# A change to a kernel

A Trainium2 kernel in raw Bass. Each change is traced through the code before it is run; then its result is given, and at the end why.

## The inputs

From the reference program:

~~~python
D_MODEL = 1024
BATCH = 1
SEQ = 256
DEPTH = 1
GRID_W = 64
ATTN_HEADS = 8
HEAD_DIM = 64
ATTN_WIDTH = ATTN_HEADS * HEAD_DIM
WIN_ROWS = 8
WIN_COLS = 16
Q_COLS = 16
BAND_COLS = 2 * WIN_COLS
CONV_WIDTH = D_MODEL - ATTN_WIDTH
CONV_K = 31
IN_WIDTH = 3 * ATTN_WIDTH + 2 * CONV_WIDTH
N_EXPERTS = 16
EC_CAPACITY_FACTOR = 2
EXPERT_FF = 2048
NORM_EPS = 1e-6
CTX_LEN = 256
N_ADA = 6
DIFF_HEADS = 8
DIFF_DH = 64
Q_W = 2 * DIFF_HEADS * DIFF_DH
K_W = 2 * DIFF_HEADS * DIFF_DH
V_W = DIFF_HEADS * 2 * DIFF_DH
ATTN_OUT = V_W
Q_BLK = 128
ROPE_BASE = 10000.0
SGU_CHUNK = 128
SGU_GROUPS = 8
SGU_W = 1024
SGU_GROUP_W = SGU_W // SGU_GROUPS
Z_W = 2 * SGU_W
GATE_W = 2 * D_MODEL
IN_W = Q_W + K_W + V_W + Z_W + GATE_W
PEER_HEADS = 8
PEER_N_KEYS = 128
PEER_N_EXPERTS = PEER_N_KEYS * PEER_N_KEYS
PEER_TOPK = 16
PEER_PK_DIM = 128
PEER_Q_DIM = 2 * PEER_PK_DIM
PEER_BLK = 128
RMS_EPS = 1e-6
_drawn_inputs = setup_inputs
def setup_inputs(seed=0):
    out = dict(first_inputs(seed))
    for name, value in second_inputs(seed + 1).items():
        if name != "x":
            out[name + "_2"] = value
    return out
def setup_inputs(seed=0):
    import zlib
    import numpy as np
    out = dict(_drawn_inputs(seed))
    spreads = {}
    factors = {'rpb': 3.313,
     'conv_ln_g': 3.01,
     'conv_ln_b': 3.164,
     'attn_out_g': 3.298,
     'conv_out_g': 3.202,
     'norm2_g': 4.326,
     'g_pre_mix_2': 6.353,
     'g_post_mix_2': 7.188,
     'g_pre_ffn_2': 2.728,
     'g_post_ffn_2': 8.0,
     'b_gate_2': 8.0,
     'lambda_q1_2': 4.053,
     'lambda_k1_2': 2.784,
     'lambda_q2_2': 8.0,
     'lambda_k2_2': 8.0,
     'subln_g_2': 8.0,
     'sgu_ln_g_2': 8.0,
     'sgu_ln_b_2': 8.0,
     'sgu_b_2': 8.0}
    for name, (base, spread) in spreads.items():
        noise = np.random.default_rng([zlib.crc32(name.encode()), seed]).standard_normal(out[name].shape)
        drawn = base * np.exp(spread * noise) if base else spread * noise
        out[name] = __import__('jax').numpy.asarray(drawn.astype(out[name].dtype))
    for name, factor in factors.items():
        out[name] = (out[name] * factor).astype(out[name].dtype)
    return out
~~~

## The kernel

This version passes the check below. Parts that the changes do not touch are left out, as marked.

~~~python
import concourse.bass as bass
import concourse.mybir as mybir
import numpy as np
F32 = mybir.dt.float32
U32 = mybir.dt.uint32
ALU = mybir.AluOpType
ACT = mybir.ActivationFunctionType
AX = mybir.AxisListType.X
MULT, ADD, SUB, MAX, EQ = ALU.mult, ALU.add, ALU.subtract, ALU.max, ALU.is_equal
NS = 6
SLOT = 4096
NARENA = 25904
PACK = [
# ... lines 14 to 36 left out
    def hit(self, owner, kind, *key, also=(), by=1):
        assert self.owner.setdefault(kind, owner) == owner, kind
        self.n[kind] = self.n.get(kind, 0) + by
        for name in ((kind, *key), *also):
            if self.dry:
                assert name not in self.value, name
                self.value[name] = kind, self.n[kind]
            else:
                assert self.value[name] == (kind, self.n[kind]), name
        return self.sem(kind), by
# ... lines 47 to 49 left out
    def wait_ge(self, *event):
        if event and not self.ev.dry:
            kind, n = self.ev.value[event]
            if self.seen.get(kind, 0) < n:
                self.eng.wait_ge(self.ev.sem(kind), n)
                self.seen[kind] = n
    def hit(self, *event, also=(), by=1):
        return self.ev.hit(self.own, *event, also=also, by=by)
    def step(self, ins):
        self.n += 1
        ins.then_inc(self.ev.sem(self.own), 1)
    def wait_step(self):
        if self.seen.get(self.own, 0) < self.n:
            self.eng.wait_ge(self.ev.sem(self.own), self.n)
            self.seen[self.own] = self.n
# ... lines 65 to 75 left out
        self.ids, self.n, self.last = list(range(8)), 0, {}
    def use(self, *group, at=None):
        b = at
        if at is None:
            b = self.ids[self.n % len(self.ids)]
            self.n += 1
        before = self.last.get(b, ())
        self.last[b] = group
        self.of[group] = b
        return b, before
    def at(self, *group):
        return self.of.get(group, 0)
def build(nc, D, out):
    from contextlib import ExitStack
    ctx = ExitStack()
    with ctx:
        PK = ctx.enter_context(nc.sbuf_tensor("PK", [128, NPACK], F32))
        AR = ctx.enter_context(nc.sbuf_tensor("AR", [128, NARENA + NS * SLOT], F32))
        PS = ctx.enter_context(nc.psum_tensor("PS", [128, 8, 512], F32))
        ev = Events(lambda name: ctx.enter_context(nc.semaphore(name)))
        banks = Banks()
        def pk(name):
            o, n = OFF[name]
            return PK[:, o:o + n]
        def ar(off, *shape):
            n = 1
            for s in shape:
                n *= s
            t = AR[:, off:off + n]
            if len(shape) == 2:
                return t.rearrange("p (a b) -> p a b", a=shape[0])
            if len(shape) == 3:
                return t.rearrange("p (a b c) -> p a b c", a=shape[0], b=shape[1])
            return t
        ident, ones = pk("ident"), pk("ones")
# ... lines 111 to 116 left out
        X, XN, HT, MOD, SM = ar(0, 2, 1024), ar(2048, 2, 1024), ar(4096, 8, 256), ar(6144, 48, 2), ar(6240, 208)
        W0 = 6448
        taken = [0]
        def small(n):
            taken[0] += n
            assert taken[0] <= 208
            return SM[:, taken[0] - n:taken[0]]
        ss1, ssc, ssa, ss2, lm, ss3, ss4 = small(2), small(2), small(2), small(2), small(4), small(2), small(2)
        COL = small(64).rearrange("p (q j) -> p q j", q=8)
# ... lines 126 to 131 stand in the diff
        o += 3072 + 1144
        DW, SQ, S1, PT = ar(o, 4, 256), ar(o + 1024, 4, 256), ar(o + 2048, 4, 2, 256), ar(o + 4096, 2, 2, 256)
        AT, MT = ar(o + 5120, 2, 512), ar(o + 6144, 8, 256)
        MR, SCP = ar(NARENA - 1280, 1024), ar(NARENA - 256, 8, 32)
        TMPR, MX, LS, BIAS = ar(o + 9472, 256), ar(o + 9728, 32), ar(o + 9760, 16), ar(o + 9776, 8, 512)
        JQ = S1[:, :, :, :].rearrange("p r a k -> p r (a k)")
        KCT, VC = ar(W0, 8, 256), ar(W0 + 2048, 2, 1024)
        o = W0 + 4096
        LATER, OH = ar(o, 8, 384), ar(o + 4096, 2, 512)
        FIRST = ar(NARENA - 1280, 8, 128)
# ... lines 142 to 150 stand in the diff
        LG, AFT, TV, TI, TF = ar(o, 2, 16), ar(o + 32, 2, 256), ar(o + 544, 32), ar(o + 576, 32).bitcast(U32), ar(o + 608, 32)
        CR, BD, REP, msk = ar(o + 640, 512), ar(SPARE + 4096, 16, 32), ar(o + 1152, 2, 4, 32), ar(o + 1472, 2)
        HCT, CX = ar(o + 1536, 8, 256), ar(o + 3584, 2, 1024)
# ... lines 154 to 159 left out
        YB, BG, BU, BH, BE = [0, 1, 2, 3], 4, 5, 6, 7
        BB = BU
# ... lines 162 to 167 left out
        DM, PAIRSUM, OYT = pk("wr").rearrange("p (x d) -> p x d", x=16), pk("wr"), HT
# ... lines 169 to 177 left out
        same32, fold, PART = pk("same32"), cw[:, 0:64].rearrange("p (m t) -> p m t", m=2), ar(o + 10240, 4, 512)
        BV, EI = ar(o + 6144, 16, 16), ar(o + 6400, 16, 16).bitcast(U32)
        DOT, WT, GT, SMX = ar(o + 6656, 16, 16), ar(o + 6912, 16, 16), ar(o + 8192, 16, 16), ar(o + 8448, 16, 4)
# ... lines 181 to 183 left out
        PAIRS = ["q", "k", "v", "z0", "z2", "ga", "gs"]
        QX2 = QX.rearrange("p a h t -> p a (h t)")
        INTO = {"q": QX2, "k": Y, "v": VX, "z0": U, "z2": VV, "ga": GA, "gs": TMPG}
        def part_of(m, a, n):
            return INTO[m][:, a, n * 512:(n + 1) * 512]
        P6, SA, SB, SA0, SA1, S50, S51 = range(15, 22)
# ... lines 190 to 192 left out
        IN = {}
        def weight(name, n):
            return D[name][n].rearrange("p (j n) -> p j n", j=8)
        def mixer_order():
# ... lines 197 to 255 left out
            for n in range(257):
# ... lines 257 to 274 left out
                if n == 253:
                    todo.append(("part", 1))
            assert not late
            return todo
# ... lines 279 to 286 stand in the diff
            free = {o + 21504: ("zn", 1)}
            for i, event in ((2, ("wq", 0, 0)), (0, ("w_bs", 0, 1)), (1, ("w_bs", 1, 1))):
                free.update({k: ("used", *event) for k in halves[i]})
# ... lines 290 to 306 left out
        def tensor(pe, w):
            banks.start()
            def turn(by, tag, src, strided, a, *after, second=None):
# ... lines 310 to 579 left out
            for e in range(16):
                for name, bk in (("gate", BG), ("upw", BU)):
                    _, before = banks.use("silu" if bk == BG else "hid", e, at=bk)
                    w.wait_ge(*before)
                    for c in range(4):
# ... lines 585 to 605 left out
                        x.then_inc(*w.hit("mm", *key, also=[("used", *key)]))
# ... lines 607 to 620 left out
            def down(dc, i, blk):
                q = QUADS[dc][i]
                key = ("down", dc, q, blk)
                b = BH + i % 2
                if blk == 0:
                    _, before = banks.use("eo", dc, q, at=b)
# ... lines 627 to 717 stand in the diff
                b, before = banks.use("kq", x, n, a)
                w.wait_ge(*before)
# ... lines 720 to 724 left out
            def rest(m, a):
                key = ("w_in2", m, a if m in ("z0", "ga", "gs") else 0)
                to = [banks.use("joined", m, n, a) for n in range(2)]
                r = PAIRS.index(m)
                w.wait_ge("biasb")
                for n in range(2):
# ... lines 731 to 733 left out
                    pe.matmul(PS[:, b, :], same32[p, r:r + 1].broadcast_to([32, 128]), BIASB[p, :], start=True, stop=False)
                w.wait_ge("in", *key)
# ... lines 736 to 743 stand in the diff
                    b, before = banks.use("zmix", a, q)
                    w.wait_ge(*before)
# ... lines 746 to 890 left out
        def vector(v, w):
# ... lines 892 to 961 left out
                        v.tensor_scalar(AT[:, a, h * 64:(h + 1) * 64], PS[:, banks.at("at", h, 1), a * 64:(a + 1) * 64],
                                        LS[:, 2 * h + a:2 * h + a + 1], None, MULT).then_inc(*w.hit("at", h, a))
# ... lines 964 to 995 left out
                v.scalar_tensor_tensor(x, PS[:, banks.at("x1", q, n, a), :], scale[:, a:a + 1], x, MULT, ADD).then_inc(
                    *w.hit("x1", q, n, a))
# ... lines 998 to 1061 left out
            for part, lo, hi in ((0, 0, 4), (1, 4, 16)):
                v.tensor_tensor(BD[0:16, lo:hi, :], TF[0:16, :].unsqueeze(1).broadcast_to([16, hi - lo, 32]),
                                ident[0:16, lo:hi].unsqueeze(2).broadcast_to([16, hi - lo, 32]), MULT).then_inc(*w.hit("bd", part))
            def picked(part, lo, hi):
                w.wait_ge("mm", "oh", part)
                for a in range(2):
                    v.tensor_scalar(OH[:, a, lo:hi], PS[:, banks.at("oh", part, 1), 0:hi - lo], pk("iota_p")[:, a:a + 1], None, EQ).then_inc(
                        *w.hit("oh", part, a))
            picked(0, 0, 128)
            v.tensor_copy(REP[0:16, 0, :, :], TF[0:16, :].unsqueeze(1).broadcast_to([16, 4, 32])).then_inc(*w.hit("rep", 0))
            v.tensor_copy(REP[0:16, 1, :, :], TV[0:16, :].unsqueeze(1).broadcast_to([16, 4, 32])).then_inc(*w.hit("rep", 1))
            for c in range(4):
                w.wait_ge("mr_row", 5 if c > 1 else 4)
                w.wait_ge("mm", "xs", c)
                v.tensor_tensor(FIRST[:, 2 * c:2 * c + 2, :], PS[:, YB[c], 0:256].rearrange("p (j t) -> p j t", j=2),
                                pk("g2")[:, 2 * c:2 * c + 2].unsqueeze(2).broadcast_to([128, 2, 128]), MULT).then_inc(*w.hit("xs", c))
                if c == 0:
                    picked(1, 128, 512)
            w.wait_ge("mm", "ig")
            for g in range(4):
# ... lines 1082 to 1090 stand in the diff
                for k, m, i, gain in ((0, 8, 0, "gpre"), (1, 8, 1, "gpre"), (2, 32, 0, "gpf")):
                    w.step(v.tensor_scalar(COL[:, k, :], MOD[:, m:m + 8, i], 1.0, None, ADD))
                    w.wait_step()
# ... lines 1094 to 1098 left out
                v.tensor_copy(COL[:, 7, :], MOD[:, 24:32, 0]).then_inc(*w.hit("col"))
# ... lines 1100 to 1114 left out
            for e in range(16):
                r = e % 2
                w.wait_ge("silu", e)
                w.wait_ge("mm", "upw", e, 3)
# ... lines 1119 to 1123 left out
                if e < 4:
                    j = 2 * e
                    w.wait_ge("mm", "xsv", j)
                    v.tensor_scalar(LATER[:, j, :], PS[:, banks.at("xsv", j), 0:384], pk("g2")[:, j:j + 1], None, MULT).then_inc(
# ... lines 1128 to 1134 left out
            w.wait_ge("in", "final_g")
            w.wait_ge("mm", "upw", 15, 3)
            for q in range(4):
# ... lines 1138 to 1206 stand in the diff
                w.step(v.tensor_tensor(ss3, ss3, ss3a, ADD))
                w.wait_step()
                rstd1("x3", ss3, ss3, 1, 1e-6)
                rstd2("x3", ss3)
                w.wait_ge("rstd", "x3")
                for i in range(2):
                    v.tensor_scalar(X[:, i, :], XG[:, i, :], ss3[:, i:i + 1], None, MULT).then_inc(*w.hit("x3", i))
            def rest(m, a):
# ... lines 1215 to 1221 stand in the diff
                r = a
                src = part_of(x, a, n)
                w.wait_ge("joined", x, n, a)
                if (x, n) != ("k", 0):
                    w.wait_ge("mm", "kq", *{("k", 1): ("k", 0), ("q", 0): ("k", 1), ("q", 1): ("q", 0)}[x, n], a)
                w.wait_ge("mm", "moved", "h3", 1)
# ... lines 1228 to 1238 left out
            def zn1():
                for a in range(2):
                    m = smv[:, 2 * a:2 * a + 1]
                    w.wait_ge("z", "z2", 1, a)
# ... lines 1243 to 1470 left out
        def scalar(act, w):
# ... lines 1472 to 1568 left out
            for a in range(2):
                i = act.activation(LG[:, a, :], PS[:, banks.at("lg"), a * 16:(a + 1) * 16], ACT.Exp, scale=ss2[:, a:a + 1],
                                   bias=lm[:, 2 + a:3 + a], accum_out=lm[:, a:a + 1])
# ... lines 1572 to 1584 left out
            for e in range(16):
# ... lines 1586 to 1592 left out
                act.activation(SG, PS[:, BG, :], ACT.Silu).then_inc(*w.hit("silu", e))
# ... lines 1594 to 1597 left out
                if e < 4:
                    j = 2 * e + 1
                    w.wait_ge("mm", "xsa", j)
                    act.activation(LATER[:, j, :], PS[:, banks.at("xsa", j), 0:384], ACT.Copy, scale=pk("g2")[:, j:j + 1]).then_inc(
                        *w.hit("xsa", j))
                w.wait_ge("mm", "hdt", e)
                act.copy(HDT[e].rearrange("p a b -> p (a b)"), PS[:, BH, :]).then_inc(*w.hit("hdt", e))
                if e == 1:
                    w.wait_ge("lamdot")
                    act.activation(lam[:, 0:2], lam[:, 0:2], ACT.Exp).then_inc(*w.hit("lamexp"))
                    w.wait_ge("in", "ctx")
                    for a in range(2):
# ... lines 1610 to 1650 stand in the diff
                    i = act.activation(HT[:, j, a * 128:(a + 1) * 128], PS[:, banks.at("moved", tag, a, 1), (j - 4) * 128:(j - 3) * 128],
                                       ACT.Identity, scale=scale[:, j:j + 1], bias=bias[:, j:j + 1])
# ... lines 1653 to 1664 stand in the diff
                if m in ("q", "k", "v"):
                    return
                for n in range(2):
# ... lines 1668 to 1674 left out
            def rope(x, n, a):
                dst = KX[:, 4 * n:4 * n + 4, a * 128:(a + 1) * 128] if x == "k" else QX[:, a, 4 * n:4 * n + 4, :]
                w.wait_ge("mm", "kq", x, n, a)
                w.wait_ge("x3", 1)
                act.copy(dst, PS[:, banks.at("kq", x, n, a), :].rearrange("p (j t) -> p j t", j=4)).then_inc(*w.hit("kq", x, n, a))
            def zn1():
                for a in range(2):
                    w.wait_ge("zc", a)
                    act.activation(Y[:, a, :], VV[:, a, :], ACT.Square, accum_out=smv[:, 4 + a:5 + a]).then_inc(*w.hit("sumsq", "zv", a))
# ... lines 1684 to 1686 left out
            def att_exp(ix):
                for q in range(2):
# ... lines 1689 to 1691 left out
                    act.activation(PP[:, ix % 2, q, :], PS[:, banks.at("exp", ix, q), :], ACT.Exp, bias=DM[:, ix, 2 + q:3 + q], scale=0.125,
                                   accum_out=LSUM[:, 2 * ix + q:2 * ix + q + 1]).then_inc(*w.hit("exp", ix, q))
# ... lines 1694 to 1758 left out
            def part(a):
# ... lines 1760 to 1762 left out
            def leave(a):
# ... lines 1764 to 1766 left out
                for m in range(2):
                    w.wait_ge("mm", "leave", a, m)
                    act.activation(QP[a][:, 4 * m:4 * m + 4, :].rearrange("p a t -> p (a t)"), PS[:, banks.at("leave", a, m), :], ACT.Square,
                                   accum_out=SMX[:, a, 2 + m:3 + m]).then_inc(*w.hit("sumsq", "out", a, m))
# ... lines 1771 to 1779 left out
        def gpsimd(pool, w):
            pool.memset(UP, 0.0).then_inc(*w.hit("up0"))
            pool.memset(SCP, 0.0).then_inc(*w.hit("scp0"))
            def ada_rows(p):
                for half in range(2):
                    w.wait_ge("mr", p, half)
                    for i in range(2):
                        r = 64 * half + 8 * p + 4 * i
                        pool.dma_start(CR[r:r + 4, :], row_buffer(p, half)[i::32, :]).then_inc(
# ... lines 1789 to 1794 stand in the diff
            def row(ix, k):
                off, free = ROWS[ix, k]
# ... lines 1797 to 1804 left out
        def sync(sp, w):
            user, turn, ids = {}, [0], [list(range(NS))]
            def load(slot, key, src, *shape, count=None):
                n = 1
                for s in shape:
                    n *= s
                dst = AR[:, place[slot]:place[slot] + n]
                if len(shape) == 2:
                    dst = dst.rearrange("p (a b) -> p a b", a=shape[0])
                elif len(shape) == 3:
                    dst = dst.rearrange("p (a b c) -> p a b c", a=shape[0], b=shape[1])
                IN[key] = dst
                if slot in user:
                    w.wait_ge("used", *user[slot])
                own = COUNT.get(slot, slot) if count is None else count
                sp.dma_start(dst, src).then_inc(*w.hit(f"slot{own}", *key, also=[("in", *key)], by=16))
                user[slot] = key
            def ring(key, src, *shape):
                slot = ids[0][turn[0] % len(ids[0])]
                turn[0] += 1
                load(slot, key, src, *shape)
# ... lines 1826 to 1828 left out
            def ahead(key, src, *shape):
                load(next(first), key, src, *shape)
# ... lines 1831 to 1853 left out
            w.wait_ge("sumsq", "attn", 1)
            load(NS + 6, ("upw", 0, 3), columns("upw", 0, 3), 2, 2048)
            ahead(("gate", 0, 2), columns("gate", 0, 2), 2, 2048)
            w.wait_ge("mm", "x1", 0, 1, 1)
# ... lines 1858 to 1864 left out
            for e in range(1, 16):
# ... lines 1866 to 1872 left out
                elif 4 <= e < 8:
                    if e == 4:
                        w.wait_ge("mm", "xsa", 7)
# ... lines 1876 to 1914 stand in the diff
                elif stage == "take" and x[0] == 0:
                    for n in range(2):
# ... lines 1917 to 1948 left out
        def _(eng):
            sync(nc.sync, Waits(eng, ev, "sp"))
        @block.tensor
        def _(eng):
# ... lines 1953 to 1969 left out
def host(inp):
# ... lines 1971 to 2008 left out
    arrays = {"pk": np.ascontiguousarray(np.concatenate([parts[n] for n, _ in PACK], 1))}
# ... lines 2010 to 2016 left out
    bias = flatb[:, idx]
# ... lines 2018 to 2021 left out
    for n in ("w_in", "w_ada_2"):
        arrays[n] = chunks(g[n][0], True)
# ... lines 2024 to 2033 stand in the diff
        gate[2 * n:2 * n + 2, 5] = g["b_gate_2"][0][n * 512:(n + 1) * 512]
        gate[2 * n:2 * n + 2, 6] = g["b_gate_2"][0][1024 + n * 512:1536 + n * 512]
# ... lines 2036 to 2039 left out
def kernel(**inputs):
# ... lines 2041 to 2043 left out
    arrays = host(inputs)
    D = {k: nc.dram_tensor(f"in_{k}", a.shape, mybir.dt.from_np(a.dtype), kind="ExternalInput").ap() for k, a in arrays.items()}
# ... lines 2046 to 2049 left out
~~~

## The check

Each version is built for the chip and then run in the instruction-level simulator with its race detector on. The run must end, and the outputs must be finite and agree with the reference within bounds. A version can fail by a data race, a semaphore race, a deadlock, NaN or inf, wrong values, a read of memory that it has not written, or a refusal by the build. The simulator fills memory that was never written with NaN and refuses most reads of bytes that still belong to an earlier tile. The race detector takes semaphore waits and drains, with what follows from them, as order. Queue order serves between TensorE's matmuls and transposes, except in the row-tile case below; on another engine it does not order a compute instruction's write after an earlier compute instruction's read, whatever the distance. It also counts as data races, when nothing orders them, two engines on one PSUM bank and 32-partition quadrant, reads included; two matmuls from different row tiles of one tiling mode into one bank and quadrant; and two Pool instructions in which different Q7 cores both read or both write the same 16 partitions, the cores being counted from each operand's start partition. A wait on an engine's compute instruction covers its earlier compute instructions. Most reads of SBUF or PSUM bytes last written under another tensor's name are refused, padding included.

## Change 1, to the kernel above

~~~diff
--- before.py
+++ after.py
@@ -126,6 +126,7 @@
         lam, ssx, smv, ss2b = small(4), small(2), small(8), small(1)
         LSUM, SSO, sub8, ssy, ss5, ss6, s8 = small(32), small(16), small(8), small(4), small(2), small(2), small(4)
         IGQ, ss3a, ss4a, s8a = small(8).rearrange("p (q k) -> p q k", q=2), small(2), small(2), small(2)
+        SQ3, SQ4 = small(6).rearrange("p (a q) -> p a q", a=2), small(6).rearrange("p (a q) -> p a q", a=2)
         lamc = lam[:, 2:3]
         o = W0
         QT, KT, VT, UP = ar(o, 4, 256), ar(o + 1024, 4, 256), ar(o + 2048, 2, 512), ar(o + 3072, 4, 286)
@@ -142,9 +143,9 @@
         XS = [(FIRST if e < 4 else LATER)[:, :, 32 * (e % 4 if e < 4 else e - 4):][:, :, 0:32] for e in range(16)]
         PLACES = [o, o + 5120, 4096]
         SG, HID = ar(o + 6144, 512), ar(o + 6656, 512)
-        GEQ, SHZ, BGT = ar(3072, 4, 256), ar(2048, 4, 63), ar(2304, 512)
+        GEQ, SHZ, BGT = ar(3072, 4, 256), ar(2048, 6, 63), ar(2432, 512)
         HDT = [ar(o + (16384, 18432, 12288, 14336)[e // 4] + e % 4 * 512, 4, 128) for e in range(16)]
-        JUNK, BIASB, EO = ar(o + 20480, 512), ar(o + 20992, 512), ar(o + 22528, 2, 512)
+        JUNK, BIASB, EO = ar(o + 20480, 2, 256), ar(o + 20992, 512), ar(o + 22528, 2, 256)
         XG = ar(o, 2, 1024)
         o += 7680
         SPARE = o + 1536
@@ -279,8 +280,41 @@
         ORDER = mixer_order()
         HEADS = [tuple(x) for stage, *x in ORDER if stage == "qm"]
         RING = [5, 2, 3, 4]
-        QUADS = [[0, 1, 2, 3], [2, 3, 0, 1]]
-        AHEAD = [(m, n) for m in ("k", "q", "v", "z2", "z0", "ga", "gs") for n in range(2)]
+        QUADS = [[0, 1, 2, 3]] * 3 + [[2, 3, 0, 1]]
+        AHEAD = [[]] + [[(m, q) for m in ("k", "q", "v", "z2", "z0")] for q in range(3)]
+        AHEAD[3] += [(m, q) for m in ("ga", "gs") for q in range(3)]
+        FIRST_PART, LAST_PART = AHEAD[1][0], AHEAD[3][-1]
+        def expert_order():
+            todo, pre = [], 0
+            for dc in range(4):
+                pieces = [(m, n, q) for m, q in AHEAD[dc] for n in range(2)]
+                total, done = len(pieces), 0
+                for b in range(16):
+                    if dc < 3:
+                        upto = total * (b - 2) // 13 if b > 2 else 0
+                    else:
+                        upto = (10 * (b - 2) // 5 if b < 8 else 10 + 12 * (b - 7) // 8) if b > 2 else 0
+                    here = pieces[done:upto]
+                    news = [(m, q) for m, n, q in here if n == 0]
+                    if dc < 3:
+                        for x in news:
+                            todo.append(("pre", pre, *x))
+                            pre += 1
+                    todo.append(("down", dc, *divmod(b, 4)))
+                    if dc == 3:
+                        for x in news:
+                            todo.append(("pre", pre, *x))
+                            pre += 1
+                    if b % 4 == 0 and b + dc:
+                        todo.append(("spread", *divmod(4 * dc + b // 4 - 1, 4)))
+                    if b == 2 and dc:
+                        todo.append(("turn", dc - 1))
+                    todo += [("piece", *x) for x in here]
+                    done = upto
+                assert done == total
+            todo += [("bias",), ("spread", 3, 3), ("biasb",)]
+            return todo
+        PHASE = expert_order()
         ROWS = {}
         def row_places():
             halves = [[NARENA + i * SLOT, NARENA + i * SLOT + 2048] for i in RING]
@@ -627,91 +661,83 @@
                     w.wait_ge(*before)
                     w.wait_ge("hdt", 4 * q + 3)
                 w.wait_ge("in", *key)
-                fq, sh = divmod(blk, 2)
-                for s2 in range(2):
+                for sh in range(4):
                     for g in range(4):
-                        x = pe.matmul(PS[32 * g:32 * g + 32, b, :], HDT[4 * q + g][:, 2 * sh + s2, fq * 32:(fq + 1) * 32], IN[key][:, g, s2, :],
-                                      start=(blk == 0 and s2 == 0), stop=(blk == 7 and s2 == 1), skip_group_check=True)
-                x.then_inc(*w.hit("mm", *key, also=[("used", *key)] + [("mm", "eo", dc, q)] * (blk == 7)))
+                        x = pe.matmul(PS[32 * g:32 * g + 32, b, 0:256], HDT[4 * q + g][:, sh, blk * 32:(blk + 1) * 32], IN[key][:, g, sh, :],
+                                      start=(blk == 0 and sh == 0), stop=(blk == 3 and sh == 3), skip_group_check=True)
+                x.then_inc(*w.hit("mm", *key, also=[("used", *key)] + [("mm", "eo", dc, q)] * (blk == 3)))
             def spread(dc, i):
                 q = QUADS[dc][i]
+                y = YB[2 + dc % 2]
+                if i == 0:
+                    _, before = banks.use("x2", dc, 1, at=y)
+                    w.wait_ge(*before)
                 w.wait_ge("geq", q)
                 w.wait_ge("eo", dc, q)
                 for a in range(2):
-                    y = YB[2 * dc + a]
-                    if i == 0:
-                        _, before = banks.use("x2", dc, a, at=y)
-                        w.wait_ge(*before)
-                    x = pe.matmul(PS[:, y, :], GEQ[:, q, a * 128:(a + 1) * 128], EO[:, i % 2, :], start=(i == 0), stop=(i == 3),
-                                  skip_group_check=True)
-                    if i == 3 and a == 0:
-                        x.then_inc(*w.hit("mm", "y", dc, a))
-                x.then_inc(*w.hit("mm", "spread", dc, q, also=[("mm", "y", dc, 1)] * (i == 3)))
-            def half_turn(a):
-                b, before = banks.use("half", a)
+                    x = pe.matmul(PS[:, y, a * 256:(a + 1) * 256], GEQ[:, q, a * 128:(a + 1) * 128], EO[:, i % 2, :], start=(i + a == 0),
+                                  stop=(i == 3), skip_group_check=True)
+                x.then_inc(*w.hit("mm", "spread", dc, i, also=[("mm", "y", dc)] * (i == 3)))
+            def quarter_turn(dc):
+                b, before = banks.use("half", dc)
                 w.wait_ge(*before)
-                w.wait_ge("xg", 0, a)
-                for j in range(4):
-                    x = pe.transpose(PS[:, b, j * 128:(j + 1) * 128], XG[:, a, j * 128:(j + 1) * 128], ident)
-                x.then_inc(*w.hit("mm", "half", a))
-            def ahead(m, n, a):
-                key = ("pre", m, n)
-                b, before = banks.use("part", m, n, a)
-                w.wait_ge(*before)
-                w.wait_ge("in", *key)
-                w.wait_ge("half", a)
-                for j in range(4):
-                    x = pe.matmul(PS[:, b, :], HT[:, j, a * 128:(a + 1) * 128], IN[key][:, j, :], start=(j == 0), stop=(j == 3))
-                if a == 0:
-                    r = PAIRS.index(m)
-                    if (m, n) == AHEAD[0]:
+                for a in range(2):
+                    w.wait_ge("xg", dc, a)
+                    for j in (2 * dc, 2 * dc + 1):
+                        x = pe.transpose(PS[:, b, (j % 2 * 2 + a) * 128:(j % 2 * 2 + a + 1) * 128], XG[:, a, j * 128:(j + 1) * 128], ident)
+                x.then_inc(*w.hit("mm", "half", dc))
+            def piece(m, n, q):
+                key = ("pre", m, q)
+                r = PAIRS.index(m)
+                for a in range(2):
+                    b, before = banks.use("part", m, n, q, a)
+                    w.wait_ge(*before)
+                    w.wait_ge("in", *key)
+                    w.wait_ge("half", q)
+                    for j in range(2):
+                        x = pe.matmul(PS[:, b, :], HT[:, 2 * q + j, a * 128:(a + 1) * 128], IN[key][:, n, j, :], start=(j == 0), stop=(j == 1))
+                    if a == 0:
+                        x.then_inc(*w.hit("mm", "part", m, n, q, a))
+                if n:
+                    if (m, q) == FIRST_PART:
                         w.wait_ge("shz")
                         _, before = banks.use("bsum", at=BB)
                         w.wait_ge(*before)
-                    r = 2 * r + n
-                    for j in range(4):
-                        pe.matmul(PS[32 * j:32 * j + 32, BB, :], SHZ[:, j, 31 - r:63 - r], IN[key][:, j, :], start=((m, n) == AHEAD[0]),
-                                  stop=((m, n) == AHEAD[-1]), skip_group_check=True)
-                x.then_inc(*w.hit("mm", "part", m, n, a, also=[("used", *key)] if a else ()))
+                    for j in range(2):
+                        for nn in range(2):
+                            g = 2 * nn + j
+                            i = pe.matmul(PS[32 * g:32 * g + 32, BB, :], SHZ[:, 2 * q + j, 31 - r:63 - r], IN[key][:, nn, j, :],
+                                          start=((m, q) == FIRST_PART), stop=((m, q) == LAST_PART), skip_group_check=True)
+                    x = i
+                x.then_inc(*w.hit("mm", "part", m, n, q, 1, also=[("used", *key)] if n else ()))
             def bias_pairs():
                 b, before = banks.use("bias4")
                 w.wait_ge(*before)
                 w.wait_ge("bsum")
                 w.wait_ge("pairsum")
                 pe.matmul(PS[:, b, :], PAIRSUM, BIASB, start=True, stop=True).then_inc(*w.hit("mm", "bias4"))
-            for i in range(4):
-                for blk in range(8):
-                    down(0, i, blk)
-                    if i and blk == 0:
-                        spread(0, i - 1)
-            spread(0, 3)
-            banks.ids = [BG, YB[0], YB[1]]
-            todo = [(m, n, a) for m, n in AHEAD for a in range(2)]
-            for i in range(4):
-                for blk in range(8):
-                    down(1, i, blk)
-                    if i and blk == 0:
-                        spread(1, i - 1)
-                    if (i, blk) == (0, 1):
-                        half_turn(0)
-                        half_turn(1)
-                    elif (i, blk) > (0, 1) and todo:
-                        ahead(*todo.pop(0))
-                    if (i, blk) == (3, 6):
-                        bias_pairs()
-            assert not todo
-            spread(1, 3)
+            for stage, *x in PHASE:
+                if stage == "down":
+                    if x == [1, 0, 0]:
+                        banks.ids = [BG, YB[0], YB[1]]
+                    down(*x)
+                elif stage == "spread":
+                    spread(*x)
+                elif stage == "turn":
+                    quarter_turn(*x)
+                elif stage == "piece":
+                    piece(*x)
+                elif stage == "bias":
+                    bias_pairs()
             keep_busy("norm", n=8, at=BG)
             banks.ids = list(range(8))
             h2m = [[("turned", "h3", a), ("moved", "h3", a)] for a in range(2)]
             def norm_turn(a):
-                for tag, j0 in (("turned", 4), ("moved", 6)):
+                for tag, j in (("turned", 6), ("moved", 7)):
                     b, before = banks.use(tag, "h3", a)
                     w.wait_ge(*before)
                     w.wait_ge("xn4", a)
-                    for j in (j0, j0 + 1):
-                        x = pe.transpose(PS[:, b, (j - j0) * 128:(j - j0 + 1) * 128], XN[:, a, j * 128:(j + 1) * 128], ident)
-                    x.then_inc(*w.hit("mm", tag, "h3", a))
+                    pe.transpose(PS[:, b, 0:128], XN[:, a, j * 128:(j + 1) * 128], ident).then_inc(*w.hit("mm", tag, "h3", a))
                 if a == 0:
                     keep_busy("turn", n=2)
             def rope(x, n, a):
@@ -736,8 +762,8 @@
                 for event in h2m[a]:
                     w.wait_ge(*event)
                 for n in range(2):
-                    for j in range(4, 8):
-                        x = pe.matmul(PS[:, to[n][0], :], HT[:, j, a * 128:(a + 1) * 128], IN[key][:, n, j - 4, :], start=False, stop=(j == 7))
+                    for j in (6, 7):
+                        x = pe.matmul(PS[:, to[n][0], :], HT[:, j, a * 128:(a + 1) * 128], IN[key][:, n, j - 6, :], start=False, stop=(j == 7))
                     x.then_inc(*w.hit("mm", "rest", m, n, a, also=[("used", *key)] if n and (a or m in ("z0", "ga", "gs")) else ()))
             def zmix(a):
                 for q in range(2):
@@ -1082,9 +1108,9 @@
                 p = slice(32 * g, 32 * g + 32)
                 v.tensor_copy(IGQ[p, :, :], PS[p, banks.at("ig"), 0:32].rearrange("p (q k g) -> p q k g", q=2, g=4)[:, :, :, g]).then_inc(
                     *w.hit("igq", g, also=[("ig",)] if g == 3 else ()))
+            w.wait_ge("msk")
             for g in range(4):
-                v.tensor_copy(PAIRSUM[:, 32 * g:32 * g + 32].rearrange("p (u r) -> p u r", u=2),
-                              pk("same32")[:, g // 2::2].unsqueeze(1).broadcast_to([128, 2, 16])).then_inc(
+                v.tensor_scalar(PAIRSUM[:, 32 * g:32 * g + 32], pk("same32"), msk[:, g // 2:g // 2 + 1], None, MULT).then_inc(
                     *w.hit("pairsum_part", g, also=[("pairsum",)] if g == 3 else ()))
             def columns():
                 w.wait_ge("mod", 5)
@@ -1138,69 +1164,90 @@
                 w.wait_ge("igq", 3)
                 v.tensor_scalar(GEQ[:, q, :], pk("iota_t"), IGQ[:, 0, q:q + 1], IGQ[:, 1, q:q + 1], EQ, MULT).then_inc(*w.hit("geq", q))
             w.wait_ge("shz0")
-            v.tensor_copy(SHZ[:, :, 31:32], COL[:, 5, 0:4].unsqueeze(2)).then_inc(*w.hit("shz"))
+            v.tensor_copy(SHZ[:, :, 31:32], COL[:, 5, 0:6].unsqueeze(2)).then_inc(*w.hit("shz"))
             def gathered(dc, i):
-                q = QUADS[dc][i]
-                w.wait_ge("mm", "eo", dc, q)
-                if dc or i > 1:
-                    w.wait_ge("mm", "spread", *((dc, QUADS[dc][i - 2]) if i > 1 else (0, QUADS[0][2 + i])))
-                v.tensor_copy(EO[:, i % 2, :], PS[:, BH + i % 2, :]).then_inc(*w.hit("eo", dc, q))
+                t = 4 * dc + i
+                w.wait_ge("mm", "eo", dc, QUADS[dc][i])
+                if t > 1:
+                    w.wait_ge("mm", "spread", *divmod(t - 2, 4))
+                v.tensor_copy(EO[:, i % 2, :], PS[:, BH + i % 2, 0:256]).then_inc(*w.hit("eo", dc, QUADS[dc][i]))
             def block_out(dc, a):
-                x = X[:, a, dc * 512:(dc + 1) * 512]
-                w.wait_ge("mm", "y", dc, a)
-                v.tensor_tensor(x, x, PS[:, YB[2 * dc + a], :], ADD).then_inc(*w.hit("x2", dc, a))
+                x = X[:, a, dc * 256:(dc + 1) * 256]
+                w.wait_ge("mm", "y", dc)
+                v.tensor_tensor(x, x, PS[:, YB[2 + dc % 2], a * 256:(a + 1) * 256], ADD).then_inc(*w.hit("x2", dc, a))
             def gained(dc, a):
-                f = slice(dc * 512, (dc + 1) * 512)
+                f = slice(dc * 256, (dc + 1) * 256)
                 w.wait_ge("in", "final_g")
                 w.wait_ge("x2", dc, a)
                 v.tensor_tensor(XG[:, a, f], X[:, a, f], IN["final_g",][:, f], MULT).then_inc(
-                    *w.hit("xg", dc, a, also=[("used", "final_g")] if dc and a else ()))
+                    *w.hit("xg", dc, a, also=[("used", "final_g")] if dc == 3 and a else ()))
+            def quarter_turn(dc):
+                w.wait_ge("mm", "half", dc)
+                v.tensor_tensor(HT[:, 2 * dc:2 * dc + 2, :], PS[:, banks.at("half", dc), :].rearrange("p (j t) -> p j t", j=2),
+                                COL[:, 0, 2 * dc:2 * dc + 2].unsqueeze(2).broadcast_to([128, 2, 256]), MULT).then_inc(*w.hit("half", dc))
+            def piece(m, n, q):
+                if q:
+                    for a in range(2):
+                        d = part_of(m, a, n)
+                        w.wait_ge("mm", "part", m, n, q, a)
+                        w.wait_ge("part", m, n, q - 1, a)
+                        v.tensor_tensor(d, d, PS[:, banks.at("part", m, n, q, a), :], ADD).then_inc(*w.hit("summed", m, n, q, a, also=[("part", m, n, q, a)]))
+            def first_sums():
+                for a in range(2):
+                    w.wait_ge("sumsq", "x3", 2, a)
+                    w.wait_ge("sumsq", "x4", 2, a)
+                    w.step(v.tensor_reduce(ss3a[:, a:a + 1], SQ3[:, a, :], AX, ADD))
+                    w.step(v.tensor_reduce(ss4a[:, a:a + 1], SQ4[:, a, :], AX, ADD))
+                    w.wait_step()
+                    w.step(v.tensor_scalar(s8a[:, a:a + 1], ss3a[:, a:a + 1], 1e-6, 1e-12, MULT, ADD))
+                    w.wait_step()
+                    v.tensor_tensor(s8a[:, a:a + 1], s8a[:, a:a + 1], ss4a[:, a:a + 1], ADD).then_inc(*w.hit("pre8", a))
+            def bias_sum():
+                w.wait_ge("mm", "part", LAST_PART[0], 1, LAST_PART[1], 1)
+                v.tensor_copy(BIASB, PS[:, BB, :]).then_inc(*w.hit("bsum"))
+            def bias_block():
+                w.wait_ge("mm", "bias4")
+                w.wait_ge("in", "b_gate")
+                v.tensor_tensor(BIASB, PS[:, banks.at("bias4"), :], BGT, ADD).then_inc(*w.hit("bsum", 4, also=[("bias4",), ("biasb",)]))
             def both_norms(a):
                 s3, s4 = ss3[:, a:a + 1], ss4[:, a:a + 1]
-                w.wait_ge("sumsq", "x3", 1, a)
+                w.wait_ge("sumsq", "x3", 3, a)
                 w.wait_ge("pre8", a)
                 w.step(v.scalar_tensor_tensor(s8[:, a:a + 1], s3, 1e-6, s8a[:, a:a + 1], MULT, ADD))
-                w.wait_ge("sumsq", "x4", 1, a)
+                w.wait_ge("sumsq", "x4", 3, a)
                 w.wait_step()
                 v.tensor_tensor(s4, s4, s8[:, a:a + 1], ADD).then_inc(*w.hit("mean", ("x4", a)))
                 rstd2(("x4", a), s4)
                 w.wait_ge("rstd", ("x4", a))
-                v.tensor_scalar(XN[:, a, 512:1024], XG[:, a, 512:1024], s4, None, MULT).then_inc(*w.hit("xn4", a))
-            for i in range(4):
-                gathered(0, i)
-            for a in range(2):
-                block_out(0, a)
-                gained(0, a)
-            for a in range(2):
-                w.wait_ge("mm", "half", a)
-                v.tensor_tensor(HT[:, 0:4, a * 128:(a + 1) * 128], PS[:, banks.at("half", a), :].rearrange("p (j t) -> p j t", j=4),
-                                COL[:, 0, 0:4].unsqueeze(2).broadcast_to([128, 4, 128]), MULT).then_inc(*w.hit("half", a))
-            for a in range(2):
-                w.wait_ge("sumsq", "x3", 0, a)
-                w.wait_ge("sumsq", "x4", 0, a)
-                w.step(v.tensor_scalar(s8a[:, a:a + 1], ss3a[:, a:a + 1], 1e-6, 1e-12, MULT, ADD))
-                w.wait_step()
-                v.tensor_tensor(s8a[:, a:a + 1], s8a[:, a:a + 1], ss4a[:, a:a + 1], ADD).then_inc(*w.hit("pre8", a))
-            for i in range(4):
-                if i == 3:
-                    w.wait_ge("mm", "part", *AHEAD[-1], 1)
-                    v.tensor_copy(BIASB, PS[:, BB, :]).then_inc(*w.hit("bsum"))
-                    w.wait_ge("mm", "bias4")
-                    w.wait_ge("in", "b_gate")
-                    v.tensor_tensor(BIASB, PS[:, banks.at("bias4"), :], BGT, ADD).then_inc(*w.hit("bias4", also=[("biasb",)]))
-                gathered(1, i)
-            block_out(1, 0)
-            gained(1, 0)
-            block_out(1, 1)
+                v.tensor_scalar(XN[:, a, 768:1024], XG[:, a, 768:1024], s4, None, MULT).then_inc(*w.hit("xn4", a))
+            for stage, *x in PHASE:
+                if stage == "bias":
+                    bias_sum()
+                elif stage == "spread":
+                    dc, i = x
+                    gathered(dc, i)
+                    if i == 3 and dc < 3:
+                        for a in range(2):
+                            block_out(dc, a)
+                            gained(dc, a)
+                elif stage == "turn":
+                    quarter_turn(*x)
+                    if x == [2]:
+                        first_sums()
+                elif stage == "piece":
+                    piece(*x)
+            block_out(3, 0)
+            gained(3, 0)
+            block_out(3, 1)
+            bias_block()
             both_norms(0)
-            gained(1, 1)
+            gained(3, 1)
             def norm_turn(a):
-                d = HT[:, 4:6, a * 128:(a + 1) * 128]
+                d = HT[:, 6, a * 128:(a + 1) * 128]
                 w.wait_ge("mm", "turned", "h3", a)
-                w.step(v.tensor_tensor(d, PS[:, banks.at("turned", "h3", a), 0:256].rearrange("p (j t) -> p j t", j=2),
-                                       COL[:, 0, 4:6].unsqueeze(2).broadcast_to([128, 2, 128]), MULT))
-                w.wait_step()
-                v.tensor_tensor(d, d, COL[:, 5, 4:6].unsqueeze(2).broadcast_to([128, 2, 128]), ADD).then_inc(*w.hit("turned", "h3", a))
+                w.wait_ge("col")
+                v.tensor_scalar(d, PS[:, banks.at("turned", "h3", a), 0:128], COL[:, 0, 6:7], COL[:, 5, 6:7], MULT, ADD).then_inc(
+                    *w.hit("turned", "h3", a))
                 if a == 0:
                     both_norms(1)
             def x3():
@@ -1215,7 +1262,7 @@
                 for n in range(2):
                     d = part_of(m, a, n)
                     w.wait_ge("mm", "rest", m, n, a)
-                    w.wait_ge("part", m, n, a)
+                    w.wait_ge("part", m, n, 2, a)
                     v.scalar_tensor_tensor(d, d, ss4[:, a:a + 1], PS[:, banks.at("joined", m, n, a), :], MULT, ADD).then_inc(
                         *w.hit("joined", m, n, a))
             def rope(x, n, a):
@@ -1610,41 +1657,39 @@
                         act.activation(CX[:, a, :], IN["ctx",][:, a, :], ACT.Square, accum_out=ssx[:, a:a + 1]).then_inc(
                             *w.hit("sumsq", "cx", a))
                     root("cx", ssx)
-            def junk(dc, a, gained):
-                if dc == 0:
-                    if a or gained:
-                        w.wait_ge("sumsq", "x3" if gained else "x4", 0, a if gained else 0)
-                    return JUNK
-                if (a, gained) == (1, 0):
-                    w.wait_ge("sumsq", "x4", 0, 1)
-                    return JUNK
-                if a:
-                    w.wait_ge("sumsq", "x3", 1, 0)
-                return ar(4096 + (gained - a) * 512, 512)
             def squares(dc, a):
-                f = slice(dc * 512, (dc + 1) * 512)
-                s3 = (ss3 if dc else ss3a)[:, a:a + 1]
+                f = slice(dc * 256, (dc + 1) * 256)
+                s3 = ss3[:, a:a + 1] if dc == 3 else SQ3[:, a, dc:dc + 1]
                 w.wait_ge("x2", dc, a)
-                act.activation(junk(dc, a, 0), X[:, a, f], ACT.Square, scale=1.0 / 32, accum_out=s3).then_inc(*w.hit("sumsq", "x3", dc, a))
+                if dc + a:
+                    w.wait_ge("sumsq", "x3", *((dc, 0) if a else (dc - 1, 1)))
+                act.activation(JUNK[:, 0, :], X[:, a, f], ACT.Square, scale=1.0 / 32, accum_out=s3).then_inc(*w.hit("sumsq", "x3", dc, a))
             def gained_squares(dc, a):
-                f = slice(dc * 512, (dc + 1) * 512)
-                s4 = (ss4 if dc else ss4a)[:, a:a + 1]
+                f = slice(dc * 256, (dc + 1) * 256)
+                s4 = ss4[:, a:a + 1] if dc == 3 else SQ4[:, a, dc:dc + 1]
                 w.wait_ge("xg", dc, a)
-                act.activation(junk(dc, a, 1), XG[:, a, f], ACT.Square, scale=1.0 / 32, accum_out=s4).then_inc(*w.hit("sumsq", "x4", dc, a))
-                if dc:
+                if dc + a:
+                    w.wait_ge("sumsq", "x4", *((dc, 0) if a else (dc - 1, 1)))
+                act.activation(JUNK[:, 1, :], XG[:, a, f], ACT.Square, scale=1.0 / 32, accum_out=s4).then_inc(*w.hit("sumsq", "x4", dc, a))
+                if dc == 3:
                     root(("x4", a), s4)
-            for a in range(2):
-                squares(0, a)
-                gained_squares(0, a)
-            for m, n in AHEAD:
-                for a in range(2):
-                    w.wait_ge("mm", "part", m, n, a)
-                    act.copy(part_of(m, a, n), PS[:, banks.at("part", m, n, a), :]).then_inc(*w.hit("part", m, n, a))
+            def piece(m, n, q):
+                if q == 0:
+                    for a in range(2):
+                        w.wait_ge("mm", "part", m, n, q, a)
+                        act.copy(part_of(m, a, n), PS[:, banks.at("part", m, n, q, a), :]).then_inc(*w.hit("part", m, n, q, a))
+            for stage, *x in PHASE:
+                if stage == "spread" and x[1] == 3 and x[0] < 3:
+                    for a in range(2):
+                        squares(x[0], a)
+                        gained_squares(x[0], a)
+                elif stage == "piece":
+                    piece(*x)
             act.activation(s8[:, 2:3], ident[:, 0:1], ACT.Sqrt)
             for a in range(2):
-                squares(1, a)
+                squares(3, a)
                 if a == 0:
-                    gained_squares(1, 0)
+                    gained_squares(3, 0)
             def moved(tag, a, scale, bias):
                 w.wait_ge("mm", "moved", tag, a, 1)
                 for j in range(4, 8):
@@ -1653,12 +1698,10 @@
                 i.then_inc(*w.hit("moved", tag, a, 1))
             def norm_turn(a):
                 w.wait_ge("mm", "moved", "h3", a)
-                for j in (6, 7):
-                    i = act.activation(HT[:, j, a * 128:(a + 1) * 128], PS[:, banks.at("moved", "h3", a), (j - 6) * 128:(j - 5) * 128],
-                                       ACT.Identity, scale=COL[:, 0, j:j + 1], bias=COL[:, 5, j:j + 1])
-                i.then_inc(*w.hit("moved", "h3", a))
+                act.activation(HT[:, 7, a * 128:(a + 1) * 128], PS[:, banks.at("moved", "h3", a), 0:128],
+                               ACT.Identity, scale=COL[:, 0, 7:8], bias=COL[:, 5, 7:8]).then_inc(*w.hit("moved", "h3", a))
                 if a == 0:
-                    gained_squares(1, 1)
+                    gained_squares(3, 1)
                 else:
                     root("x3", ss3)
             def rest(m, a):
@@ -1789,6 +1832,11 @@
                             *w.hit(f"mr_row{p}", half, i, also=[("mr_row", p)] if half + i == 2 else (), by=16))
             for p in range(5):
                 ada_rows(p)
+            w.wait_ge("x1", 0, 1, 1)
+            w.step(pool.memset(msk, 0.0))
+            w.wait_step()
+            w.step(pool.memset(msk[0:64, 0:1], 1.0))
+            pool.memset(msk[64:128, 1:2], 1.0).then_inc(*w.hit("msk"))
             ada_rows(5)
             w.wait_ge("mm", "upw", 15, 3)
             pool.memset(SHZ, 0.0).then_inc(*w.hit("shz0"))
@@ -1876,39 +1924,31 @@
                     load(P6, ("ctx_k", e - 4) if e < 6 else ("ctx_v", e - 6), weight("w_kv_2", e - 4), 8, 512)
             def down(dc, i, blk):
                 q = QUADS[dc][i]
-                ring(("down", dc, q, blk), D["w_down"][dc, q, blk].rearrange("p (g s n) -> p g s n", g=4, s=2), 4, 2, 512)
-            def early(i, slot):
-                m, n = AHEAD[i]
-                load(slot, ("pre", m, n), D["w_in_2"][PAIRS.index(m), 0][:, n * 2048:(n + 1) * 2048].rearrange("p (j n) -> p j n", j=4), 4, 512)
+                ring(("down", dc, q, blk), D["w_down"][dc, q, blk].rearrange("p (g s n) -> p g s n", g=4, s=4), 4, 4, 256)
+            def early(t, m, q):
+                load((S50, S51)[t % 2], ("pre", m, q), D["w_in_2"][PAIRS.index(m), q].rearrange("p (n j c) -> p n j c", n=2, j=2), 2, 2, 512)
             ids[0], turn[0] = [2, 3, 4, 5, SA, SB], 0
             w.wait_ge("mm", "vc", 1, 1)
-            for i in range(4):
-                for blk in range(8):
-                    if (i, blk) == (0, 5):
+            for stage, *x in PHASE:
+                if stage == "pre":
+                    early(*x)
+                elif stage == "down":
+                    if x == [0, 1, 1]:
                         w.wait_ge("mm", "upw", 15, 3)
-                    if (i, blk) == (0, 6):
-                        w.wait_ge("mm", "upw", 15, 3)
+                    elif x == [0, 1, 2]:
                         load(NS + 2, ("final_g",), D["final_g"].partition_broadcast(128), 1024)
                         sp.dma_start(BGT, D["b_gate_2"]).then_inc(*w.hit("bgate", also=[("in", "b_gate")], by=16))
-                    down(0, i, blk)
-            user[SA0] = user[SA1] = user[SA]
-            user[S50] = user[S51] = user[5]
-            ids[0], turn[0] = [2, 3, 4], 0
-            for i in range(4):
-                for blk in range(8):
-                    d = 8 * i + blk
-                    if d % 2 == 0 and d < 12:
-                        early(d // 2, (SA0, SA1, S50, S51, SA0, SA1)[d // 2])
-                    elif d % 2 == 0 and 14 <= d < 2 * len(AHEAD) + 2:
-                        early(d // 2 - 1, (S50, S51)[(d // 2 - 1) % 2])
-                    down(1, i, blk)
-            user[5] = user[S51]
+                    elif x == [1, 0, 0]:
+                        user[S50] = user[S51] = user[5]
+                        ids[0], turn[0] = [2, 3, 4], 0
+                    down(*x)
+            user[5] = user[S50]
             turn[0], ids[0] = 0, RING
             for stage, *x in ORDER:
                 if stage == "rest" and (x[1] == 0 or x[0] in ("z0", "ga", "gs")):
-                    ring(("w_in2", x[0], x[1]), D["w_in_2"][PAIRS.index(x[0]), 1].rearrange("p (n j c) -> p n j c", n=2, j=4), 2, 4, 512)
+                    ring(("w_in2", x[0], x[1]), D["w_in_2"][PAIRS.index(x[0]), 3].rearrange("p (n j c) -> p n j c", n=2, j=2), 2, 2, 512)
                 elif stage == "zn1":
-                    w.wait_ge("mm", "y", 1, 1)
+                    w.wait_ge("mm", "y", 3)
                     load(NS + 2, ("rows",), D["rows"].partition_broadcast(128), 2, 1024)
                 elif stage == "bs" and x[1] == 0:
                     square(("w_bs", *x), "w_branch_sgu_2", x[0])
@@ -2024,10 +2064,10 @@
     for n in ("w_branch_attn_2", "w_branch_sgu_2", "w_out_2", "peer_w_query_2"):
         arrays[n] = chunks(g[n][0], False)
     arrays["w_kv_2"] = chunks(g["w_in_2"][0][:, 1024:3072], False)
-    arrays["w_in_2"] = g["w_in_2"][0].reshape(2, 4, 128, 7, 2, 512).transpose(3, 0, 2, 4, 1, 5).reshape(7, 2, 128, 4096)
+    arrays["w_in_2"] = g["w_in_2"][0].reshape(4, 2, 128, 7, 2, 512).transpose(3, 0, 2, 4, 1, 5).reshape(7, 4, 128, 2048)
     for n in ("w_gate", "w_up"):
         arrays[n] = g[n][0]
-    arrays["w_down"] = g["w_down"][0].reshape(4, 4, 4, 128, 2, 2, 2, 512).transpose(6, 0, 2, 4, 3, 1, 5, 7).reshape(2, 4, 8, 128, 4096)
+    arrays["w_down"] = g["w_down"][0].reshape(4, 4, 4, 128, 4, 4, 256).transpose(5, 0, 2, 3, 1, 4, 6).reshape(4, 4, 4, 128, 4096)
     arrays["final_g"] = g["final_g"]
     gate = np.zeros((4, 32, 512), f)
     for n in range(2):
~~~

### Trace

1. The hunks in diff order.
- `SQ3`, `SQ4`: 12 more floats of `SM`.
- `SHZ` is 6x63, `BGT` moves to 2432, and `JUNK` and `EO` become 2x256.
- `QUADS`, `AHEAD` and a shared list `PHASE` in four quarters.
- Tensor: `down` in 4 blocks, `spread` into banks 2/3, `quarter_turn`, `piece`, 1-chunk `norm_turn`, `rest` on j = 6, 7.
- Vector: `PAIRSUM` through `msk`, `gathered`, `block_out`, `piece`, `first_sums`, a split bias, `both_norms` on 768:1024.
- Scalar: quarter squares, copies at q = 0 only.
- Pool: three `msk` memsets.
- Sync: loads driven by `PHASE`.
- Host: new `w_in_2` and `w_down` layouts.

2. Space. The printed `small` calls give 16 + 64 + 15 + 68 + 14 = 177, and 12 more give 189, under 208. `SHZ` spans 2048..2426, `BGT` 2432..2944, `GEQ` 3072..4096: disjoint. `XN[:, 0, 768:1024]` is 2816..3072 and overlaps `BGT`. Does its write follow the read of `BGT`? `bias_block()` precedes `both_norms(0)`, which waits on "rstd". Vector produces that after Scalar's "root", which follows Vector's "mean", an increment later than the bias add, so the wait covers the read. `XN[:, 1, 768:1024]` covers the end of `GEQ`, whose last readers precede "y" 3, already waited. Closed.

3. Host layouts. `w_down` as (q, g, fq, p, sh, dc, n), transposed 5,0,2,3,1,4,6, is dc, q, fq, p, g, sh, n. That is 4·4·256 = 4096 per partition, matching the load and `HDT[...][:, sh, blk*32:...]`. `w_in_2` becomes m, q, p, n, j, c with 2048 per partition, matching `early` and the index 3 of `rest`, where j-6 runs over 0, 1.

4. `expert_order` by hand. dc = 0 has no pieces. dc = 1 has 10: b = 3 gives 0, b = 4 gives 1, b = 15 gives 10. dc = 3 has 22: b = 3 gives 2, b = 7 gives 10, b = 8 gives 11, b = 15 gives 10 + 96//8 = 22. The assert holds. Spreads come out (0,0) at b = 4, (0,3) at dc = 1 b = 0, and (3,3) at the end.

5. Can the engines wait in a circle? Tensor, Vector, Scalar and Sync walk the same list. `gathered(t)` needs "eo" t, complete earlier, and spread t-2, also earlier. A down into bank 6 or 7 needs the copy two groups back. Sync's `pre` t needs the n = 1 piece of t-2, three pieces before its own first piece. For dc = 1, 2 at most one piece falls in a block, so it lies in an earlier block. In dc = 3 at most two fall in a block, so it again lies in an earlier one. Nothing circular results.

6. PSUM bits in `spread`: `start=(i + a == 0)`. The Trainium skill's PSUM page says that a first matmul clears the whole bank's bits in the written quadrants, and that later ones overwrite where clear. The a = 0 start clears 512 columns; a = 1 then overwrites 256:512 at i = 0 and adds afterwards. For dc = 2 bank 2 is taken again after `("x2", 0, 1)`. `down` starts each quadrant once, at blk = 0, sh = 0. Both are right.

7. Bias sums. Groups g = 2*nn+j are written once each per (m, q), in the n = 1 piece, with start only at ("k", 0). Rows r = 0..6 hold j contributions, n in partitions 0..63 or 64..127. `PAIRSUM` columns 32g+c take `same32` masked by `msk[:, g//2]`, so output group g has n = g//2, in accord with `gate[2*n:2*n+2, 5]`. `LAST_PART` is ("gs", 2), and its n = 1 completion is attached after the bias matmuls.

8. `msk`. Who writes it? Pool: full memset, `wait_step`, then partitions 0:64 column 0 and 64:128 column 1. The full memset and the one starting at 64 involve different cores on the same partitions, and the step wait orders them; the other two share none. Vector waits "msk" before reading. Pool waits only for an earlier Vector "x1" before `ada_rows(5)`, so "mr_row" 5 is still reached. The bytes at 19696..19698 lie outside every printed mixer buffer; `place` and some buffers are left out, so full freedom cannot be shown.

9. Part sums. Scalar copies q = 0; Vector waits `("part", m, n, q-1, a)` and adds q = 1, 2, with the alias recording kind "summed". Banks 4, 0, 1 are reused after that same event. `rest` waits q = 2. Chunks 0..5 are scaled by `ss4` once, while 6 and 7 come through `XN`.

10. Do part destinations overwrite `HDT` while dc 2 or 3 needs it? With o = 10544, `HDT` holds 22832..31024, q = 2, 3 lying at 22832..26928. "ga" begins at b = 8 of dc = 3, after groups 2 and 3 in `[2, 3, 0, 1]` were consumed. The other five begin in dc = 1; the space 12592..22832 fits exactly five 2048-word tiles. Their definitions are left out, so this rests on the shape of the schedule.

11. Slots. dc = 0 loads 16 downs over six slots, and index 5 (x = [0,1,1]) carries the "upw" wait as the first SB load did. Slot 5's last is index 15, handed to `S50` and `S51`. The pre numbers run 0..20, so the last is in `S50`, as `user[5] = user[S50]` says; Tensor's order covers number 19. The removed `SA0`/`SA1` users matter only to unseen later loads.

12. Statistics. `first_sums` waits "sumsq" x3 and x4 of quarter 2, which cover quarters 0 and 1; its reduces are followed by `wait_step`. `JUNK` halves are each guarded by their own earlier square. `x3()` adds `ss3a` once. The new `norm_turn` is one multiply-add after "col", so it drops the intermediate wait safely.

13. Weighing. No fault was met. The riskiest accesses are the early part writes of step 10, closed as far as printed by the ga/gs placement after b = 8 and Tensor order, and the `msk` bytes, closed by the Pool step and the "msk" wait. What remains is in the unseen placements. The forecast is that the version passes.

Verdict before the run: it passes the check (chance of passing: 77 in 100).

### Result

The version passed the check. It also gave the right result on a Trainium2 chip.

## Why change 1 passed

A near version failed with a data race:

~~~text
PsumBankConflict: PSUM bank conflict (core 0): DVE READ(PS) and the earlier PE WRITE(PS) both use PSUM bank 2, partitions 0-31, and nothing orders them: the earlier instruction is PE instruction #1971 and engine DVE is only synchronized with PE instructions through #1970.
Prior Instruction I-2886 :  PE Matmult out=[dt.float32@PS_set+1280:[[4096, 128], [1, 256]]] in=[dt.float32@AR_set+33328:[[50480, 128], [1, 256]], dt.float32@AR_set+3968:[[50480, 128], [1, 128]]] start_tensor_calc=False stop_tensor_calc=True tile_size=(128, 128) tile_position=(0, 0)  update:S[s_mm]++1
[cut]
~~~

From that version to this one:

~~~diff
--- before.py
+++ after.py
@@ -676,9 +676,7 @@
                 w.wait_ge("eo", dc, q)
                 for a in range(2):
-                    x = pe.matmul(PS[:, y, a * 256:(a + 1) * 256], GEQ[:, q, a * 128:(a + 1) * 128], EO[:, i % 2, :], start=(i == 0),
+                    x = pe.matmul(PS[:, y, a * 256:(a + 1) * 256], GEQ[:, q, a * 128:(a + 1) * 128], EO[:, i % 2, :], start=(i + a == 0),
                                   stop=(i == 3), skip_group_check=True)
-                    if i == 3 and a == 0:
-                        x.then_inc(*w.hit("mm", "y", dc, a))
-                x.then_inc(*w.hit("mm", "spread", dc, i, also=[("mm", "y", dc, 1)] * (i == 3)))
+                x.then_inc(*w.hit("mm", "spread", dc, i, also=[("mm", "y", dc)] * (i == 3)))
             def quarter_turn(dc):
                 b, before = banks.use("half", dc)
@@ -1176,5 +1174,5 @@
             def block_out(dc, a):
                 x = X[:, a, dc * 256:(dc + 1) * 256]
-                w.wait_ge("mm", "y", dc, a)
+                w.wait_ge("mm", "y", dc)
                 v.tensor_tensor(x, x, PS[:, YB[2 + dc % 2], a * 256:(a + 1) * 256], ADD).then_inc(*w.hit("x2", dc, a))
             def gained(dc, a):
@@ -1951,5 +1949,5 @@
                     ring(("w_in2", x[0], x[1]), D["w_in_2"][PAIRS.index(x[0]), 3].rearrange("p (n j c) -> p n j c", n=2, j=2), 2, 2, 512)
                 elif stage == "zn1":
-                    w.wait_ge("mm", "y", 1, 1)
+                    w.wait_ge("mm", "y", 3)
                     load(NS + 2, ("rows",), D["rows"].partition_broadcast(128), 2, 1024)
                 elif stage == "bs" and x[1] == 0:
~~~

The easiest place to break is `spread`. Both `a` halves of a quarter share one PSUM bank, `PS[:, y, a * 256:(a + 1) * 256]`, and Vector reads that bank in `block_out`. The passing code gives one completion, `("mm", "y", dc)`, on the last matmul of `a` = 1, and `block_out` waits on it for both halves.

The near version also signalled `("mm", "y", dc, a)` after `a` = 0. In its message the output `PS_set+1280` is bank 2, column 256, and `AR_set+3968` is `GEQ` with `q` = 3, `a` = 1. So PE #1971 is the `a` = 1 matmul, and Vector was synchronized only through #1970, the `a` = 0 matmul. The reader is likely `block_out(0, 0)`, since the message gives only a DVE read of bank 2. The rule comes from the message and the PSUM page: two engines on one bank and quadrant collide even at disjoint columns.

The same diff changes `start=(i == 0)` to `start=(i + a == 0)`. By the PSUM page the old form's second start clears the bits of the `a` = 0 columns, so the `i` = 1 matmul would overwrite the first partial sum. That loss is not shown: the race was reported first.

The trace in hindsight. The forecast was right. Step 6 decided the accumulate half correctly: `start=(i + a == 0)` clears the bank once, and the `a` = 1 columns then overwrite. It did not ask whether Vector could read the `a` = 0 half while TensorE wrote `a` = 1 in the same bank, which is what the near version's message shows. Step 13 named other accesses as riskiest. 

Step 10 rested on left-out definitions of the part destinations, and steps 8 and 11 partly on unseen placements and later loads. The pass settles those doubts for the checker, and the correct chip result agrees.

To carry over. When a change packs two accumulation halves that are open at once into the same quadrants of one PSUM bank, check both that no matmul after their first there has the start flag and that the reader waits for the last write of either half, since disjoint columns do not separate two engines.
